# A change to a kernel

A Trainium2 kernel in Tile. Each change is traced through the code before it is run; then its result is given, and at the end why.

## The inputs

From the reference program:

~~~python
D_MODEL = 1024
BATCH = 1
SEQ = 1024
DEPTH = 1
MLA_HEADS = 8
MLA_Q_LORA = 256
MLA_KV_LORA = 128
MLA_NOPE = 64
MLA_ROPE = 32
MLA_V = 64
ROPE_THETA = 10000.0
Q_BLOCK = 128
GDN_HEADS = 4
GDN_DK = 128
GDN_DV = 128
GDN_CONV = 5
GDN_CHUNK = 64
D_FF = 4 * D_MODEL
EPS = 1e-6
MLA_WIDTH = MLA_HEADS * MLA_V
GDN_QK = GDN_HEADS * GDN_DK
GDN_WIDTH = GDN_HEADS * GDN_DV
GDN_QKV = 2 * GDN_QK + GDN_WIDTH
IN_SPLITS = (MLA_Q_LORA, MLA_KV_LORA, MLA_ROPE, GDN_QKV,
             GDN_HEADS, GDN_HEADS, GDN_HEADS, GDN_HEADS,
             GDN_WIDTH, D_MODEL, D_MODEL)
D_IN = (MLA_Q_LORA + MLA_KV_LORA + MLA_ROPE + GDN_QKV + 4 * GDN_HEADS
        + GDN_WIDTH + 2 * D_MODEL)
kernel_name = "hybrid_mla_gdn_gated_merge_encoder"
_drawn_inputs = setup_inputs
def setup_inputs(seed: int = 0) -> dict:
    key = jax.random.key(seed)
    ks = jax.random.split(key, 24)
    f32 = jnp.float32
    def nrm(k, shape, fan_in):
        return jax.random.normal(k, shape, f32) * (fan_in ** -0.5)
    def gain(k, shape):
        return 1.0 + 0.01 * jax.random.normal(k, shape, f32)
    x = jax.random.normal(ks[0], (BATCH, SEQ, D_MODEL), f32)
    offset = jax.random.randint(ks[1], (BATCH, 1), 0, 1024, dtype=jnp.int32)
    positions = (jnp.arange(SEQ, dtype=jnp.int32)[None, :] + offset).astype(jnp.int32)
    a_f = jax.random.uniform(ks[10], (DEPTH, GDN_HEADS), f32, 1.0, 16.0)
    a_b = jax.random.uniform(ks[11], (DEPTH, GDN_HEADS), f32, 1.0, 16.0)
    dt_f = jnp.exp(jax.random.uniform(ks[12], (DEPTH, GDN_HEADS), f32, math.log(1e-3), math.log(1e-1)))
    dt_b = jnp.exp(jax.random.uniform(ks[13], (DEPTH, GDN_HEADS), f32, math.log(1e-3), math.log(1e-1)))
    return {
        "x": x,
        "positions": positions,
        "norm1_w": gain(ks[2], (DEPTH, D_MODEL)),
        "w_in": nrm(ks[3], (DEPTH, D_MODEL, D_IN), D_MODEL),
        "q_norm_w": gain(ks[4], (DEPTH, MLA_Q_LORA)),
        "w_uq": nrm(ks[5], (DEPTH, MLA_Q_LORA, MLA_HEADS * (MLA_NOPE + MLA_ROPE)), MLA_Q_LORA),
        "kv_norm_w": gain(ks[6], (DEPTH, MLA_KV_LORA)),
        "w_ukv": nrm(ks[7], (DEPTH, MLA_KV_LORA, MLA_HEADS * (MLA_NOPE + MLA_V)), MLA_KV_LORA),
        "conv_w": nrm(ks[8], (DEPTH, GDN_CONV, GDN_QKV), GDN_CONV),
        "a_log_f": jnp.log(a_f),
        "dt_bias_f": dt_f + jnp.log(-jnp.expm1(-dt_f)),
        "a_log_b": jnp.log(a_b),
        "dt_bias_b": dt_b + jnp.log(-jnp.expm1(-dt_b)),
        "gdn_norm_w": gain(ks[9], (DEPTH, GDN_DV)),
        "w_proj_a": nrm(ks[14], (DEPTH, MLA_WIDTH, D_MODEL), MLA_WIDTH),
        "w_proj_b": nrm(ks[15], (DEPTH, GDN_WIDTH, D_MODEL), GDN_WIDTH),
        "w_out": nrm(ks[16], (DEPTH, D_MODEL, D_MODEL), D_MODEL),
        "norm2_w": gain(ks[17], (DEPTH, D_MODEL)),
        "w_ff1": nrm(ks[18], (DEPTH, D_MODEL, D_FF), D_MODEL),
        "w_ff2": nrm(ks[19], (DEPTH, D_FF, D_MODEL), D_FF),
        "final_norm_w": gain(ks[20], (D_MODEL,)),
    }
def setup_inputs(seed=0):
    import zlib
    import numpy as np
    out = dict(_drawn_inputs(seed))
    spreads = {}
    factors = {'norm1_w': 8.0,
     'q_norm_w': 29.255,
     'kv_norm_w': 32.392,
     'a_log_b': 4.549,
     'gdn_norm_w': 38.088,
     'norm2_w': 37.686,
     'final_norm_w': 35.236}
    for name, (base, spread) in spreads.items():
        noise = np.random.default_rng([zlib.crc32(name.encode()), seed]).standard_normal(out[name].shape)
        drawn = base * np.exp(spread * noise) if base else spread * noise
        out[name] = __import__('jax').numpy.asarray(drawn.astype(out[name].dtype))
    for name, factor in factors.items():
        out[name] = (out[name] * factor).astype(out[name].dtype)
    return out
~~~

## The kernel

This version passes the check below. Parts that the changes do not touch are left out, as marked.

~~~python
import math
from contextlib import ExitStack
import numpy as np
import concourse.bass as bass
import concourse.tile as tile
from concourse import mybir
from concourse._compat import with_exitstack
from concourse.masks import make_identity
F32 = mybir.dt.float32
F32R = mybir.dt.float32r
I32 = mybir.dt.int32
AF = mybir.ActivationFunctionType
ALU = mybir.AluOpType
AX = mybir.AxisListType
PSUM = bass.MemoryType.PSUM
DRAM = bass.MemoryType.DRAM
D = 1024
S = 1024
DFF = 4096
NH = 8
H = 4
C = 128
N = S // C
EPS = 1e-6
SCALE = 1.0 / math.sqrt(96.0)
GMIN = -120.0
MAGIC = 12582912.0
HALF = 512
ORDER = "kkkmrvGGklGtvSvvGsciiSigiigcSSgiQigQQiiQgQgQigQgiQqgigoggiKVKVViKgigogigzzqggzqKqzggV"
PIECES = tuple((i, i + 256) for i in range(0, S, 256))
K0 = 6
LEAD, LAG = 3, 2
VS, VS2 = (3, 4), (0, 1)
HQ = 0
NP = (4, 4, 4, 4, 3, 3, 2, 0)
NUNIT = 32
NFILL = 5
class Mem:
    def __init__(self, pool, tag, n):
        self.pool, self.tag, self.n = pool, tag, n
        self.live, self.k, self.peak = 0, 0, 0
    def alloc(self, r=False):
        self.live += 1
        self.k += 1
        self.peak = max(self.peak, self.live)
        assert self.live <= self.n, "no room"
        t = self.pool.tile([128, 1024], F32R if r else F32, tag=self.tag,
                           name=f"{self.tag}{self.k}", bufs=self.n)
        return Buf(self, t, r)
    def pair(self):
        return self.alloc(True), self.alloc(True)
class Buf:
    def __init__(self, mem, t, r):
        self.mem = mem
        self.r = t if r else None
        self.ap = t.bitcast(F32) if r else t
    def free(self):
        self.mem.live -= 1
def bc(ap, n):
    return ap.unsqueeze(2).to_broadcast([ap.shape[0], ap.shape[1], n])
def bcm(ap, n):
    return ap.unsqueeze(1).to_broadcast([ap.shape[0], n, ap.shape[1]])
@with_exitstack
def block_kernel(ctx: ExitStack, tc: tile.TileContext, xT, pos, cpar, gpar, w_in, w_uq, w_ukv,
                 w_proj, w_out, w_ff1, w_ff2, out):
    nc = tc.nc
    V, G, A, T = nc.vector, nc.gpsimd, nc.scalar, nc.tensor
    cp = ctx.enter_context(tc.tile_pool(name="cp", bufs=1))
    wp = ctx.enter_context(tc.tile_pool(name="wp", bufs=1))
    psA = ctx.enter_context(tc.tile_pool(name="psA", bufs=2, space=PSUM))
    psB = ctx.enter_context(tc.tile_pool(name="psB", bufs=4, space=PSUM))
    dr = ctx.enter_context(tc.tile_pool(name="dr", bufs=1, space=DRAM))
    up = ctx.enter_context(tc.tile_pool(name="up", bufs=1))
    mem, fill = Mem(up, "u", NUNIT), Mem(up, "f", NFILL)
    bp = ctx.enter_context(tc.tile_pool(name="bp", bufs=1))
    sp = ctx.enter_context(tc.tile_pool(name="sp", bufs=1))
    def big(name):
        return bp.tile([128, 4096], F32, tag="b", name=name)
    def pa(name):
        return psA.tile([128, 1024], F32, tag="A", name=name)
    def pb(name):
        return psB.tile([128, 512], F32, tag="B", name=name)
    ident = cp.tile([128, 128], F32, name="ident")
    make_identity(nc, ident)
    ones = cp.tile([128, 128], F32, name="ones")
    V.memset(ones, 1.0)
    par = cp.tile([128, cpar.shape[1]], F32, name="par")
    nc.sync.dma_start(par, cpar)
    gp = cp.tile([64, 2], F32, name="gp")
    nc.sync.dma_start(gp, gpar)
    N1, N2, NF, QN, KVN, GN, CW, FREQ, PHI = 0, 8, 16, 24, 26, 27, 28, 88, 89
    def pcol(i):
        return par[:, i:i + 1]
    eps_t = cp.tile([128, 4], F32, name="eps_t")
    V.memset(eps_t[:, 0:1], EPS)
    V.memset(eps_t[:, 1:2], 128.0 * EPS * EPS)
    V.memset(eps_t[:, 2:3], 1.0)
    def wtile(src, name):
        raw = wp.tile([128, 1024], F32, tag="wraw", name=f"{name}_r", bufs=3)
        nc.sync.dma_start(raw, src)
        hi = wp.tile([128, 1024], F32R, tag="whi", name=f"{name}_h", bufs=2)
        A.copy(hi, raw)
        lo = wp.tile([128, 1024], F32R, tag="wlo", name=f"{name}_l", bufs=2)
        V.tensor_tensor(lo, raw, hi.bitcast(F32), ALU.subtract)
        return hi, lo
    HS = [slice(0, HALF), slice(HALF, 2 * HALF)]
    def mm_pass(ps, w, x, start, stop):
        for sl in HS:
            T.matmul(ps[:, sl], w, x[:, sl], start=start, stop=stop)
    def mm3(ps, w, k0, xs):
        n = len(xs)
        for k, x in enumerate(xs):
            wk = w[0][:, (k0 + k) * 128:(k0 + k + 1) * 128]
            mm_pass(ps, wk, x[0].r, k == 0, False)
            mm_pass(ps, wk, x[1].r, False, False)
        for k, x in enumerate(xs):
            mm_pass(ps, w[1][:, (k0 + k) * 128:(k0 + k + 1) * 128], x[0].r, False, k == n - 1)
    def split(h, l, src, eng=V):
        A.copy(h.r, src)
        eng.tensor_tensor(l.r, src, h.ap, ALU.subtract)
    nosync = mybir.DependencyInfo(mybir.DependencyClass.NoSync, mybir.DependencyReason.DATA)
    def ln_exp_table(after):
        pre = A.preload_act_table_set("natural_log_exp_and_others")
        tc.add_manual_dep(pre.ins, after.ins.name, nosync, reason="table")
        def before(ins):
            tc.add_manual_dep(ins.ins, pre.ins.name, nosync, reason="table")
        return before
    def rsqrt(dst, ps, scale, eps, m, t, after=None):
        before = ln_exp_table(after) if after is not None else lambda ins: None
        before(A.activation(dst, ps, AF.Ln, bias=eps, scale=scale))
        A.activation(dst, dst, AF.Exp, scale=-0.5)
        A.activation(t, dst, AF.Square)
        A.activation(m, ps, AF.Identity, bias=eps, scale=scale)
        V.scalar_tensor_tensor(t, t, -0.5, m, ALU.mult, ALU.mult)
        V.scalar_tensor_tensor(dst, t, 1.5, dst, ALU.add, ALU.mult)
    cnt = [0]
    def half(name):
        cnt[0] += 1
        return sp.tile([128, 512], F32, tag="s", name=f"{name}{cnt[0]}", bufs=4)
    def rsqrt_bc(dst, ps, scale, eps, after=None):
        for i, sl in enumerate(HS):
            rsqrt(dst.ap[:, sl], ps[:, sl], scale, eps, half("m"), half("t"),
                  None if i else after)
    w0, xt = [], []
    nw = par[:, N1:N1 + 8]
    for k in range(8):
        if k < 2:
            raw = wp.tile([128, 1024], F32, tag="wraw", name=f"wi{k}_r", bufs=3)
            w0.append(raw)
            w3, src = (x.rearrange("p (k c) -> p k c", k=8) for x in (raw, w_in[k]))
            parts = (slice(0, 2), slice(2, 8))
            nc.sync.dma_start(w3[:, parts[0]], src[:, parts[0]])
        xt.append(mem.alloc())
        nc.sync.dma_start(xt[k].ap, xT[k * 128:(k + 1) * 128, :])
        if k < 2:
            nc.sync.dma_start(w3[:, parts[1]], src[:, parts[1]])
            for ks in parts:
                V.tensor_tensor(w3[:, ks], w3[:, ks], bc(nw[:, ks], 128), ALU.mult)
    pz = [pa("ps_z0"), pa("ps_z1")]
    for i, k in [(i, k) for k in range(K0) for i in range(2)] + \
            [(i, k) for i in range(2) for k in range(K0, 8)]:
        mm_pass(pz[i], w0[i][:, k * 128:(k + 1) * 128], xt[k].ap, k == 0, k == 7)
    psn = [pb("ps_n1a"), pb("ps_n1b")]
    acc = fill.alloc()
    for k in range(8):
        sq = acc if k == 0 else fill.alloc()
        last = A.activation(sq.ap, xt[k].ap, AF.Square)
# ... lines 168 to 176 left out
    r1 = fill.alloc()
# ... lines 178 to 182 left out
    for ps, z in zip(pz, zb):
# ... lines 184 to 192 left out
    def z_tile(i):
        if i < 2:
            return zb[i]
        w = wtile(w_in[i], f"wi{i}")
        ps = pa(f"ps_z{i}")
        mm3(ps, w, 0, xs)
        return ps
    def conv_tile(dst, i, ch, slow=False):
        z = z_tile(i)
        if slow:
# ... lines 203 to 206 left out
        A.activation(dst, z, AF.Copy, scale=pcol(c + 2))
# ... lines 208 to 216 left out
    kn = cp.tile([128, 32], F32, name="kn")
    d_ks = dr.tile([H, 128, 1024], F32, name="d_ks")
    d_vs = dr.tile([H, 128, 1024], F32, name="d_vs")
    kn_last, vl, vT, qT, Gv, OFv, ZF, ZB, tabs, wts = [], [], {}, {}, {}, {}, [], [], [], {}
    late = [None]
    def stack(src, h, dram):
        t = fill.alloc()
        for q in range(2):
            pst = pb(f"ps_st{h}_{q}")
            for n in range(4):
                o = (q * 4 + n) * C
                T.transpose(pst[:, n * C:(n + 1) * C], src.ap[:, o:o + C], ident)
            A.copy(t.ap[:, HS[q]], pst)
        A.dma_start(dram[h], t.ap)
        return t
    def s_k(h):
        conv_tile(kT[h].ap, h, 4 + h)
        t = stack(kT[h], h, d_ks)
        for n in range(N):
            ins = A.activation(t.ap[:, n * C:(n + 1) * C], t.ap[:, n * C:(n + 1) * C], AF.Square,
                               accum_out=kn[:, h * N + n:h * N + n + 1])
        t.free()
        kn_last[:] = [ins]
        if h == 1:
            r1.free()
            for t in xt:
                t.free()
    zm, d_misc = [], dr.tile([16, 1024], F32, name="d_misc")
    def s_m(_):
        ps = z_tile(4)
        zm.append(mem.alloc())
        A.copy(zm[0].ap, ps)
        G.dma_start(d_misc, zm[0].ap[0:16, :])
    (i_gc, i_be, i_r, i_kd, i_cw, i_br, i_a, i_b, i_c, i_s0, i_s1, i_s2) = range(12)
    sm = cp.tile([64, 4], F32, name="sm")
    rk = cp.tile([128, 64], F32, name="rk")
    rt = cp.tile([128, 64], F32, name="rt")
    st = cp.tile([128, 6, 64], F32, name="st")
    dg = cp.tile([64, 64], F32, name="dg")
    egl = cp.tile([128, 64], F32, name="egl")
    d_vl = dr.tile([4, 64, 128], F32, name="d_vl")
    sv = cp.tile([128, 3, 64], F32, name="sv")
    lo32, hi32, rev = slice(0, 32), slice(32, 64), slice(None, None, -1)
    def L(i, p=slice(0, 64), c=slice(None)):
        t = vl[i // 8]
        return t.ap.rearrange("p (q c) -> p q c", q=8)[p, i % 8, c]
# ... lines 263 to 267 left out
        ta, tb, tcc, hor = L(i_a), L(i_b), L(i_c), L(i_s0)
        V.tensor_scalar(ta, ta, gp[:, 0:1], None, ALU.add)
        V.scalar_tensor_tensor(tb, ta, -1.0, ta, ALU.mult, ALU.max)
        A.activation(tb, tb, AF.Exp, scale=-1.0)
# ... lines 272 to 295 left out
        A.activation(kd, gc, AF.Exp, scale=-1.0, bias=sm[:, 1:2])
# ... lines 297 to 321 left out
    d_rt = dr.tile([2, 128, 1024], F32, name="d_rt")
# ... lines 323 to 355 left out
    d_g = dr.tile([H, N, 2, 64, 64], F32, name="d_g")
    SYs = []
    def s_G(h):
        t = mem.alloc()
        for q in range(2):
            psg = pb(f"ps_g{h}_{q}")
            for n in range(4):
                kc = kT[h].ap[:, (q * 4 + n) * C:(q * 4 + n + 1) * C]
                T.matmul(psg[:, n * C:(n + 1) * C], kc, kc, start=True, stop=True)
            A.copy(t.ap[:, HS[q]], psg)
        Gv[h] = t.ap.rearrange("p (n c) -> p n c", n=N)
        for f in range(2):
            G.dma_start(d_g[h, :, f].rearrange("n a b -> a n b"),
                        Gv[h][f * 64:(f + 1) * 64, :, f * 64:(f + 1) * 64])
    def s_s(_):
        SY = big("SY")
# ... lines 372 to 389 left out
    d_kr = dr.tile([64, 1024], F32, name="d_kr")
    def s_t(_):
        krs = mem.alloc()
        G.tensor_tensor(zm[0].ap[q64], zm[0].ap[q64], ang[0].ap[q64], ALU.mult)
        A.copy(krs.ap[64:96, :], zm[0].ap[96:128, :])
        A.copy(krs.ap[96:128, :], zm[0].ap[64:96, :])
        G.tensor_tensor(krs.ap[q64], krs.ap[q64], zm[0].ap[q64], ALU.add)
        A.dma_start(d_kr, krs.ap[q64])
        for t in (ang[0], krs, zm[0]):
            t.free()
    def s_v(h):
        vT[h] = mem.alloc()
        conv_tile(vT[h].ap, 5 + h, 8 + h, slow=True)
    def s_S(h):
        stack(vT[h], h, d_vs).free()
        vT[h].free()
    d_x = dr.tile([128, 64, 64], F32, name="d_x")
# ... lines 407 to 421 left out
    d_z = dr.tile([20, 128, 1024], F32, name="d_z")
    def s_g(i):
        ps = z_tile(16 + i)
        t = fill.alloc()
        late[0] = A.activation(t.ap, ps, AF.Silu if i < 4 else AF.Sigmoid)
        A.dma_start(d_z[i], t.ap)
        t.free()
    d_q = dr.tile([NH, 128, 1024], F32, name="d_q")
    d_k = dr.tile([NH // 2, 128, 1024], F32, name="d_k")
    d_v = dr.tile([8, 128, 512], F32, name="d_v")
# ... lines 432 to 439 left out
        ps = pa(name)
# ... lines 441 to 456 left out
    def s_c(i):
        if i == 0:
            lat[0] = lora_norm(9, 2, 256, QN, "ps_cq")
        else:
            lat[1] = lora_norm(11, 1, 128, KVN, "ps_ck")[0]
# ... lines 462 to 477 left out
    def s_K(h):
        if h == 0:
            wts["k"] = wtile(w_ukv, "wkv")
        psk = pa(f"ps_kk{h}")
        mm3(psk, wts["k"], h, [lat[1]])
        t = fill.alloc()
        A.copy(t.ap, psk)
        A.dma_start(d_k[h], t.ap)
        t.free()
    def s_V(i):
        for kb in (2 * i, 2 * i + 1):
            ks = slice(kb * 128, (kb + 1) * 128)
            psv = pb(f"ps_vv{kb}")
            for j, (a, b) in enumerate(((0, 0), (0, 1), (1, 0))):
                T.matmul(psv, lat[1][a].r[:, ks], wts["k"][b][:, 512:1024], start=j == 0, stop=j == 2)
            t = half("v")
            A.copy(t, psv)
            A.dma_start(d_v[kb], t)
        if i == 3:
            for t in lat[1]:
                t.free()
# ... lines 499 to 503 left out
        for p0, b0, j0 in ((64, i * 16, 0), (0, 32 + i * 16, 64)):
# ... lines 505 to 517 left out
    lo, hi = slice(0, 64), slice(64, 128)
# ... lines 519 to 567 left out
    def s_q(h):
        qT[h] = mem.alloc()
        late[0] = conv_tile(qT[h].ap, 12 + h, h, slow=True)
# ... lines 571 to 573 left out
    seen = dict.fromkeys(steps, 0)
# ... lines 575 to 577 left out
    last = late[0]
# ... lines 579 to 581 left out
    KST, VST = [mem.alloc() for _ in range(H)], [mem.alloc() for _ in range(H)]
# ... lines 583 to 585 left out
    def nh(lst, n, h):
        return lst[h].ap[:, n * C:(n + 1) * C]
    KQ = []
# ... lines 589 to 601 left out
    OT = [mem.alloc().ap for _ in range(H)]
    state = [None, None]
    hsl = [slice(h * 128, (h + 1) * 128) for h in range(H)]
    prep = {}
# ... lines 606 to 611 left out
        src = d_gc.rearrange("(d h n) c -> d n h c", d=2, h=H)[d, n]
# ... lines 613 to 616 left out
        G.affine_select(out=arv, in_=arv, pattern=[[0, H], [sg, C]], base=0,
                        channel_multiplier=-sg, compare_op=ALU.is_ge, fill=-1e6)
# ... lines 619 to 627 left out
        prep[step, d] = t0, ar, qs
    def st_k(c):
        step, d, n, cs, cols = c["key"]
        c["t1"] = mem.alloc()
        c["R"], c["vn"] = c["t1"].ap[:, 0:512], c["t1"].ap[:, 512:1024]
        if step:
            pk = pb(f"ps_k{d}_{n}")
            for h in range(H):
                T.matmul(pk[:, hsl[h]], kT[h].ap[:, cs], state[d][:, hsl[h]], start=True, stop=True)
            for h in range(H):
                V.scalar_tensor_tensor(c["R"][:, hsl[h]], pk[:, hsl[h]],
                                       st[:, i_cw, cols[h]:cols[h] + 1], nh(VST, n, h),
                                       ALU.mult, ALU.add)
# ... lines 641 to 703 left out
    def attn_scores(h, qb):
        (qh, ql), (kh, kl) = qk[h]
        qsl = slice(qb * 128, (qb + 1) * 128)
        pss = pa(f"ps_s{h}_{qb}")
        for i, (a, b) in enumerate(((qh, kh), (qh, kl), (ql, kh))):
            for sl in HS:
                T.matmul(pss[:, sl], a.r[:, qsl], b.r[:, sl], start=i == 0, stop=i == 2)
        with tc.high_priority(30):
            sx = sp.tile([128, 2], F32, tag="sx", name=f"sx{h}_{qb}", bufs=6)
            V.tensor_reduce(sx[:, 0:1], pss, AX.X, ALU.max, negate=True)
            P = mem.alloc()
            A.activation(P.ap, pss, AF.Exp, bias=sx[:, 0:1], accum_out=sx[:, 1:2])
# ... lines 716 to 718 left out
        if qb == N - 1:
            for p in qk.pop(h):
                for t in p:
                    t.free()
    def attn_transpose(h, qb):
        qp, qq = divmod(qb, 2)
        if qq == 0:
            PTs[h, qp] = [mem.pair() for _ in range(2)]
        P = Ps.pop((h, qb))
        for kg in range(2):
            pt = pb(f"ps_pt{h}_{qb}_{kg}")
            for k in range(4):
                ko = (kg * 4 + k) * 128
# ... lines 732 to 734 left out
            hv, hf_, lv = (x.rearrange("p (k c) -> p k c", k=4)[:, :, qq * 128:(qq + 1) * 128]
                           for x in (hh.r, hh.ap, ll.r))
            A.copy(hv, p3)
            V.tensor_tensor(lv, p3, hf_, ALU.subtract)
        P.free()
    def attn_out(h, qp):
        nope, rope = slice(0, 64), slice(64, 128)
        if h % 2:
            nope, rope = rope, nope
        PT = PTs.pop((h, qp))
        pso = pb(f"ps_pv{h}_{qp}")
        for kg in range(2):
            for k in range(4):
                kb = kg * 4 + k
                for i in range(2):
                    T.matmul(pso[:, 0:256], VC[kb].r[:, h * 128:(h + 1) * 128],
                             PT[kg][i].r[:, k * 256:(k + 1) * 256],
                             start=kb == 0 and i == 0, stop=kb == 7 and i == 1)
            for t in PT[kg]:
                t.free()
        tmp = sp.tile([128, 256], F32, tag="so", name=f"so{h}_{qp}", bufs=2)
        A.copy(tmp[nope], pso[rope, 0:256])
        V.tensor_tensor(OA[h // 2][nope, qp * 256:(qp + 1) * 256], pso[nope, 0:256],
                        tmp[nope], ALU.add)
    d_s = dr.tile([H, 128, 1024], F32, name="d_s")
    def spill_q():
        for h in range(H):
            A.activation(qT[h].ap, qT[h].ap, AF.Square, scale=128.0 * math.sqrt(EPS))
            nc.sync.dma_start(d_s[h], qT[h].ap)
            qT[h].free()
    VC = []
    spare = (("whi", 2), ("wlo", 2), ("wraw", 3))
    def load_v(i):
        raw = wp.tile([128, 1024], F32, tag="wraw", name=f"vr{i}", bufs=3)
        nc.sync.dma_start(raw.rearrange("p (b c) -> p b c", b=2),
                          d_v[2 * i:2 * i + 2].rearrange("b p c -> p b c"))
        for kb in (2 * i, 2 * i + 1):
            if kb < 3:
                t = wp.tile([128, 1024], F32R, tag=spare[kb][0], name=f"vc{kb}", bufs=spare[kb][1])
                t = Buf(mem, t, True)
            else:
                t = mem.alloc(True)
            VC.append(t)
            p4 = raw[:, (kb % 2) * 512:(kb % 2 + 1) * 512].rearrange("p (e t v) -> p e t v", t=2, v=64)
            v5, f5 = (x.rearrange("p (e t c) -> p e t c", t=2, c=128) for x in (t.r, t.ap))
            for t, eng in ((0, G), (1, V)):
                hs, ls = slice(t * 64, t * 64 + 64), slice(64 - t * 64, 128 - t * 64)
                A.copy(v5[:, :, t, hs], p4[:, :, t, :])
                eng.tensor_tensor(v5[:, :, t, ls], p4[:, :, t, :], f5[:, :, t, hs], ALU.subtract)
    before = ln_exp_table(last)
    for d in range(2):
        scan_prep(0, d)
    for step in range(N):
# ... lines 788 to 791 left out
        for d in range(2):
            n = step if d == 0 else N - 1 - step
            cc.append({"key": (step, d, n, slice(n * C, (n + 1) * C),
                               [d * 32 + h * N + n for h in range(H)])})
        for i, f in enumerate((st_k, st_v, st_s, st_o)):
            for c in cc:
                f(c)
            if i == 1 and step + 1 < N:
                for d in range(2):
                    scan_prep(step + 1, d)
            if i == 3 and step in VS:
                load_v(VS.index(step))
            if i == 3 and step + 2 == N:
                for t in KQ[1:3]:
                    t.free()
                for _ in load_head(0):
                    pass
            if i == 1 and step + 1 == N:
                for qb in range(LEAD):
                    attn_scores(0, qb)
# ... lines 812 to 815 left out
    def delta_norm(h):
        o = OT[h]
        t1, r = fill.alloc(), fill.alloc()
        nc.sync.dma_start(t1.ap, d_s[h])
        A.activation(r.ap, o, AF.Square)
        V.tensor_tensor(t1.ap, t1.ap, r.ap, ALU.add)
        yield
        ps = [pb(f"ps_on{h}{i}") for i in range(2)]
        for i, sl in enumerate(HS):
            T.matmul(ps[i], ones, t1.ap[:, sl], start=True, stop=True)
        yield
        for i, sl in enumerate(HS):
            rsqrt(r.ap[:, sl], ps[i], 1.0 / 128.0, eps_t[:, 1:2], half("m"), half("t"))
            yield
        nc.sync.dma_start(t1.ap, d_z[h])
# ... lines 831 to 839 left out
    OA = [OAb[:, i * 1024:(i + 1) * 1024] for i in range(4)]
    items = [(h, qb) for h in range(NH) for qb in range(N)]
    heads = [load_head(1)]
    oab = []
    def split_oa():
        for i in range(2):
            oab.append(mem.pair())
            for sl in HS:
                split_part(i, sl, G)
                yield
    def split_part(i, sl, eng=V):
        a, b = oab[i]
        A.copy(a.r[:, sl], OA[i][:, sl])
        eng.tensor_tensor(b.r[:, sl], OA[i][:, sl], a.ap[:, sl], ALU.subtract)
    for i in range(len(items) + LAG):
        if i + LEAD < len(items):
            h, qb = items[i + LEAD]
            attn_scores(h, qb)
            if qb == HQ and h:
                heads.append(load_head(h + 1) if h + 1 < NH else split_oa())
            if (h, qb) == (NH - 1, 6):
                wp0 = wtile(w_proj[0], "wp0")
        if i in VS2:
            load_v(2 + VS2.index(i))
        if i < len(items):
            attn_transpose(*items[i])
        if i >= LAG and items[i - LAG][1] % 2:
            h, qb = items[i - LAG]
            attn_out(h, qb // 2)
            if h == NH - 1:
                if qb == 5:
                    for src in OA[2:]:
                        oab.append(mem.pair())
                    split_part(2, slice(0, 1024))
                    split_part(3, slice(0, 768))
                elif qb == 7:
                    split_part(3, slice(768, 1024))
        if heads and next(heads[0], heads) is heads:
            heads.pop(0)
    assert not heads
    for t in VC[3:]:
        t.free()
    norms = [p for h in range(H) for p in [delta_norm(h)] * 6]
    part, mg = [], []
    for i in range(2):
        for m in range(8):
            if m % 2 == 0:
                w = wtile(w_proj[i * 4 + m // 2], f"wp{i}_{m}") if i + m else wp0
            sg = fill.alloc()
            nc.sync.dma_start(sg.ap, d_z[4 + i * 8 + m])
            ps = pa(f"ps_p{m}_{i}")
            mm3(ps, w, m % 2 * 4, oab[i * 4:i * 4 + 4])
            if i == 0:
                part.append(mem.alloc())
                with tc.high_priority(200):
                    V.tensor_tensor(part[m].ap, ps, sg.ap, ALU.mult)
                for p in norms[:NP[m]]:
                    next(p, None)
                del norms[:NP[m]]
            else:
                with tc.high_priority(200):
                    V.tensor_tensor(sg.ap, ps, sg.ap, ALU.mult)
                V.tensor_tensor(sg.ap, sg.ap, part[m].ap, ALU.add)
                part[m].free()
                mg.append(mem.pair())
                split(*mg[m], sg.ap)
            sg.free()
        for a, b in oab[i * 4:i * 4 + 4]:
            a.free()
            b.free()
    YB = big("YB")
    Y = [YB[:, i * 1024:(i + 1) * 1024] for i in range(4)] + [fill.alloc().ap for _ in range(4)]
    x2 = []
    xsq = fill.alloc()
    for m in range(8):
        w = wtile(w_out[m], f"wo{m}")
        nc.sync.dma_start(Y[m], xT[m * 128:(m + 1) * 128, :])
        ps = pa(f"ps_w{m}")
        mm3(ps, w, 0, mg)
        V.tensor_tensor(Y[m], ps, Y[m], ALU.add)
        for hf in range(2):
            sl = slice(hf * HALF, (hf + 1) * HALF)
            if m == 0:
                A.activation(xsq.ap[:, sl], Y[m][:, sl], AF.Square)
            else:
                sq = half("q")
                A.activation(sq, Y[m][:, sl], AF.Square)
                V.tensor_tensor(xsq.ap[:, sl], xsq.ap[:, sl], sq, ALU.add)
        a, b = mem.pair()
        A.activation(a.r, Y[m], AF.Copy, scale=pcol(N2 + m))
        V.scalar_tensor_tensor(b.r, Y[m], pcol(N2 + m), a.ap, ALU.mult, ALU.subtract)
        x2.append((a, b))
    for a, b in mg:
        a.free()
        b.free()
    r2 = xsq
    def norm2():
        for sl in HS:
            ps = pb("ps_n2")
            T.matmul(ps, ones, xsq.ap[:, sl], start=True, stop=True)
            rsqrt(r2.ap[:, sl], ps, 1.0 / D, eps_t[:, 0:1], half("m"), half("t"))
    NG = 8
    us = {}
    def ff1(g):
        us[g] = []
        for i in range(4):
            f = g * 4 + i
            w = wtile(w_ff1[f], f"w1_{f}")
            ps = pa(f"ps_f{f}")
            mm3(ps, w, 0, x2)
            if f == 0:
                norm2()
            a, b = mem.pair()
            for hf in range(2):
                sl = slice(hf * HALF, (hf + 1) * HALF)
                t = half("t")
                V.scalar_tensor_tensor(t, ps[:, sl], 0.0, r2.ap[:, sl], ALU.max, ALU.mult)
                A.activation(a.r[:, sl], t, AF.Square)
                V.tensor_tensor(t, t, t, ALU.mult)
                V.tensor_tensor(b.r[:, sl], t, a.ap[:, sl], ALU.subtract)
            us[g].append((a, b))
    def ff2(g):
        for mp in range(4):
            w = wtile(w_ff2[g * 4 + mp], f"w2_{g}_{mp}")
            for mm in range(2):
                m = mp * 2 + mm
                ps = pa(f"ps_y{g}_{m}")
                mm3(ps, w, mm * 4, us[g])
                V.tensor_tensor(Y[m], ps, Y[m], ALU.add)
        for a, b in us[g]:
            a.free()
            b.free()
    for g in range(NG):
        ff1(g)
        if g:
            ff2(g - 1)
    for a, b in x2:
        a.free()
        b.free()
    r2.free()
    w2 = []
    for mp in range(4):
        raw = wp.tile([128, 1024], F32, tag="wraw", name=f"w2_{NG - 1}_{mp}r", bufs=3)
        nc.sync.dma_start(raw, w_ff2[(NG - 1) * 4 + mp])
        a, b = mem.pair()
        split(a, b, raw)
        w2.append((a.r, b.r))
    xsq, r3 = mem.alloc(), mem.alloc()
    def finish(sl, n):
        ps = pb(f"ps_n3{n}")
        T.matmul(ps[:, 0:n], ones, xsq.ap[:, sl], start=True, stop=True)
        rsqrt(r3.ap[:, sl], ps[:, 0:n], 1.0 / D, eps_t[:, 0:1], half("m")[:, 0:n], half("t")[:, 0:n])
        for m in range(8):
            if m % 2 == 0:
                yield
            V.scalar_tensor_tensor(Y[m][:, sl], Y[m][:, sl], pcol(NF + m), r3.ap[:, sl],
                                   ALU.mult, ALU.mult)
            nc.sync.dma_start(out[m * 128:(m + 1) * 128, sl], Y[m][:, sl])
    rest = iter(())
    for t0, t1 in PIECES:
        sl, n = slice(t0, t1), t1 - t0
        for m in range(8):
            wh, wl = w2[m // 2]
            ps = pb(f"ps_y{m}_{t0}")
            for j, (w, i) in enumerate(((wh, 0), (wh, 1), (wl, 0))):
                for k in range(4):
                    o = ((m % 2) * 4 + k) * 128
                    x = us[NG - 1][k][i].r
                    T.matmul(ps[:, 0:n], w[:, o:o + 128], x[:, sl], start=j + k == 0,
                             stop=j == 2 and k == 3)
            V.tensor_tensor(Y[m][:, sl], ps[:, 0:n], Y[m][:, sl], ALU.add)
            if m == 0:
                A.activation(xsq.ap[:, sl], Y[m][:, sl], AF.Square)
            else:
                sq = half("q")
                A.activation(sq[:, 0:n], Y[m][:, sl], AF.Square)
                (G if m < 6 else V).tensor_tensor(xsq.ap[:, sl], xsq.ap[:, sl], sq[:, 0:n], ALU.add)
            if m > 1:
                next(rest, None)
        rest = finish(sl, n)
    for _ in rest:
        pass
def _blocks(w, kt=8):
    k, m = w.shape
    return np.ascontiguousarray(w.reshape(k // 128, 128, m // 128, 128).transpose(2, 1, 0, 3)
                                .reshape(m // 128, 128, k))
def _layout(i):
    f = np.float32
    a = {}
    a["xT"] = np.ascontiguousarray(np.asarray(i["x"])[0].T)
    a["pos"] = np.ascontiguousarray(np.asarray(i["positions"])[0])
    j = np.arange(0, 32, 2, dtype=f)
    inv = (f(1.0) / np.power(f(10000.0), j / f(32.0))).astype(f)
    cpar = np.zeros((128, 92), f)
    cpar[:, 0:8] = np.asarray(i["norm1_w"])[0].reshape(8, 128).T
    cpar[:, 8:16] = np.asarray(i["norm2_w"])[0].reshape(8, 128).T
    cpar[:, 16:24] = np.asarray(i["final_norm_w"]).reshape(8, 128).T
    cpar[:, 24:26] = np.asarray(i["q_norm_w"])[0].reshape(2, 128).T
    cpar[:, 26] = np.asarray(i["kv_norm_w"])[0]
    cpar[:, 27] = np.asarray(i["gdn_norm_w"])[0]
    cpar[:, 28:88] = np.asarray(i["conv_w"])[0].T.reshape(12, 128, 5).transpose(1, 0, 2).reshape(128, 60)
    cpar[64:128, 88] = np.tile(inv, 4)
    cpar[64:96, 89] = math.pi / 2
    cpar[96:112, 89] = math.pi
    a["cpar"] = cpar
    gpar = np.empty((64, 2), f)
    for c, (n0, n1) in enumerate((("dt_bias_f", "dt_bias_b"), ("a_log_f", "a_log_b"))):
        gpar[:, c] = np.repeat(np.concatenate([np.asarray(i[n0])[0], np.asarray(i[n1])[0]]), N)
    a["gpar"] = gpar
    w = np.asarray(i["w_in"])[0]
    misc = np.zeros((D, 128), f)
    misc[:, 0:16] = w[:, 1952:1968]
    misc[:, 64:96] = w[:, 384:416]
    misc[:, 96:112] = w[:, 400:416]
    misc[:, 112:128] = w[:, 384:400]
    a["w_in"] = _blocks(np.concatenate(
        [w[:, 928:1440], misc, w[:, 1440:1952], w[:, 0:384], w[:, 416:928], w[:, 1968:4528]], 1))
    uq = np.asarray(i["w_uq"])[0]
    cols = []
    for h in range(NH):
        o = uq[:, h * 96:(h + 1) * 96]
        nope, r1, r2 = o[:, 0:64], o[:, 64:80], o[:, 80:96]
        cols += [r1, r2, r2, r1, nope] if h % 2 else [nope, r1, r2, r2, r1]
    a["w_uq"] = np.ascontiguousarray(_blocks(np.concatenate(cols, 1)).reshape(2, 4, 128, 256)
                                     .transpose(0, 2, 1, 3).reshape(2, 128, 1024))
    ukv = np.asarray(i["w_ukv"])[0].reshape(128, NH, 2, 64)
    a["w_ukv"] = np.ascontiguousarray(ukv.transpose(0, 2, 1, 3).reshape(128, 1024))
    wp = [_blocks(np.asarray(i[n])[0]).reshape(4, 2, 128, 512) for n in ("w_proj_a", "w_proj_b")]
    a["w_proj"] = np.concatenate(wp).transpose(0, 2, 1, 3).reshape(8, 128, 1024)
    a["w_out"] = _blocks(np.asarray(i["w_out"])[0])
    a["w_ff1"] = _blocks(np.asarray(i["w_ff1"])[0])
    f2 = np.asarray(i["w_ff2"])[0].reshape(8, 4, 128, 4, 2, 128)
    a["w_ff2"] = np.ascontiguousarray(f2.transpose(0, 3, 2, 4, 1, 5).reshape(32, 128, 1024))
    return {k: np.ascontiguousarray(v) for k, v in a.items()}
_ORDER = ["xT", "pos", "cpar", "gpar", "w_in", "w_uq", "w_ukv", "w_proj", "w_out", "w_ff1", "w_ff2"]
def kernel(**inputs):
    import concourse.bacc as bacc
    from concourse.bass_utils import run_bass_kernel_spmd
    arrays = _layout(inputs)
    nc = bacc.Bacc("TRN2", target_bir_lowering=False, num_devices=1)
    args = [nc.dram_tensor(n, arrays[n].shape, mybir.dt.from_np(arrays[n].dtype),
                           kind="ExternalInput").ap() for n in _ORDER]
    out = nc.dram_tensor("outT", (D, S), F32, kind="ExternalOutput").ap()
    with tile.TileContext(nc) as tc:
        block_kernel(tc, *args, out)
    r = run_bass_kernel_spmd(nc, [arrays], core_ids=[0])
    return np.ascontiguousarray(r.results[0]["outT"].T)[None]
~~~

## The check

Each version is built for the chip and then run in the instruction-level simulator with its race detector on. The run must end, and the outputs must be finite and agree with the reference within bounds. A version can fail by a data race, a semaphore race, a deadlock, NaN or inf, wrong values, a read of memory that it has not written, or a refusal by the build. The simulator fills memory that was never written with NaN and refuses most reads of bytes that still belong to an earlier tile. Tile gives a tile its slot at its first write; tiles of one tag take their slots in the order in which the code first writes them, while other ready work may be reordered; a deadlock over slots is found when the kernel is built. The race detector takes semaphore waits and drains, with what follows from them, as order. Queue order serves between TensorE's matmuls and transposes, except in the row-tile case below; on another engine it does not order a compute instruction's write after an earlier compute instruction's read, whatever the distance. It also counts as data races, when nothing orders them, two engines on one PSUM bank and 32-partition quadrant, reads included; two matmuls from different row tiles of one tiling mode into one bank and quadrant; and two Pool instructions in which different Q7 cores both read or both write the same 16 partitions, the cores being counted from each operand's start partition. A wait on an engine's compute instruction covers its earlier compute instructions. Most reads of SBUF or PSUM bytes last written under another tensor's name are refused, padding included.

## Change 1, to the kernel above

~~~diff
--- before.py
+++ after.py
@@ -62,7 +62,7 @@
     return ap.unsqueeze(1).to_broadcast([ap.shape[0], n, ap.shape[1]])
 @with_exitstack
 def block_kernel(ctx: ExitStack, tc: tile.TileContext, xT, pos, cpar, gpar, w_in, w_uq, w_ukv,
-                 w_proj, w_out, w_ff1, w_ff2, out):
+                 w_proj, w_out, w_ff1, w_ff2, w_ff2t, out):
     nc = tc.nc
     V, G, A, T = nc.vector, nc.gpsimd, nc.scalar, nc.tensor
     cp = ctx.enter_context(tc.tile_pool(name="cp", bufs=1))
@@ -98,9 +98,9 @@
     def wtile(src, name):
         raw = wp.tile([128, 1024], F32, tag="wraw", name=f"{name}_r", bufs=3)
         nc.sync.dma_start(raw, src)
-        hi = wp.tile([128, 1024], F32R, tag="whi", name=f"{name}_h", bufs=2)
+        hi = wp.tile([128, 1024], F32R, tag="ws", name=f"{name}_h", bufs=4)
         A.copy(hi, raw)
-        lo = wp.tile([128, 1024], F32R, tag="wlo", name=f"{name}_l", bufs=2)
+        lo = wp.tile([128, 1024], F32R, tag="ws", name=f"{name}_l", bufs=4)
         V.tensor_tensor(lo, raw, hi.bitcast(F32), ALU.subtract)
         return hi, lo
     HS = [slice(0, HALF), slice(HALF, 2 * HALF)]
@@ -763,7 +763,7 @@
             nc.sync.dma_start(d_s[h], qT[h].ap)
             qT[h].free()
     VC = []
-    spare = (("whi", 2), ("wlo", 2), ("wraw", 3))
+    spare = (("ws", 4), ("ws", 4), ("wraw", 3))
     def load_v(i):
         raw = wp.tile([128, 1024], F32, tag="wraw", name=f"vr{i}", bufs=3)
         nc.sync.dma_start(raw.rearrange("p (b c) -> p b c", b=2),
@@ -909,8 +909,38 @@
             b.free()
     YB = big("YB")
     Y = [YB[:, i * 1024:(i + 1) * 1024] for i in range(4)] + [fill.alloc().ap for _ in range(4)]
-    x2 = []
+    LT, RT = HS
+    XT = [[None] * 8 for _ in range(4)]
     xsq = fill.alloc()
+    def operand(src, scale=None):
+        t = mem.alloc(True)
+        if scale is None:
+            A.copy(t.r[:, LT], src)
+            V.tensor_tensor(t.r[:, RT], src, t.ap[:, LT], ALU.subtract)
+        else:
+            A.activation(t.r[:, LT], src, AF.Copy, scale=scale)
+            V.scalar_tensor_tensor(t.r[:, RT], src, scale, t.ap[:, LT], ALU.mult, ALU.subtract)
+        return t
+    t1s = {}
+    def x_even(j):
+        y, n = Y[2 * j], pcol(N2 + 2 * j)
+        XT[j][1] = operand(y[:, LT], n)
+        t1s[j] = half("t1")
+        V.tensor_tensor(t1s[j], y[:, RT], y[:, LT], ALU.subtract)
+        A.activation(t1s[j], t1s[j], AF.Copy, scale=n)
+        XT[j][5] = operand(t1s[j])
+    def x_odd(j):
+        y0, y1, n0, n1 = Y[2 * j], Y[2 * j + 1], pcol(N2 + 2 * j), pcol(N2 + 2 * j + 1)
+        XT[j][2] = operand(y1[:, LT], n1)
+        XT[j][3] = operand(y1[:, RT], n1)
+        t2, t3 = t1s.pop(j), half("t3")
+        V.scalar_tensor_tensor(t2, y1[:, RT], n1, t2, ALU.mult, ALU.subtract)
+        XT[j][6] = operand(t2)
+        A.activation(t3, y0[:, RT], AF.Copy, scale=n0)
+        V.scalar_tensor_tensor(t3, y1[:, RT], n1, t3, ALU.mult, ALU.subtract)
+        XT[j][7] = operand(t3)
+        V.scalar_tensor_tensor(t2, y1[:, LT], n1, t2, ALU.mult, ALU.subtract)
+        XT[j][4] = operand(t2)
     for m in range(8):
         w = wtile(w_out[m], f"wo{m}")
         nc.sync.dma_start(Y[m], xT[m * 128:(m + 1) * 128, :])
@@ -925,62 +955,235 @@
                 sq = half("q")
                 A.activation(sq, Y[m][:, sl], AF.Square)
                 V.tensor_tensor(xsq.ap[:, sl], xsq.ap[:, sl], sq, ALU.add)
-        a, b = mem.pair()
-        A.activation(a.r, Y[m], AF.Copy, scale=pcol(N2 + m))
-        V.scalar_tensor_tensor(b.r, Y[m], pcol(N2 + m), a.ap, ALU.mult, ALU.subtract)
-        x2.append((a, b))
+        if m < 4:
+            (x_odd if m % 2 else x_even)(m // 2)
     for a, b in mg:
         a.free()
         b.free()
+    x_even(2)
+    x_even(3)
+    x_odd(2)
+    x_odd(3)
     r2 = xsq
     def norm2():
         for sl in HS:
             ps = pb("ps_n2")
             T.matmul(ps, ones, xsq.ap[:, sl], start=True, stop=True)
             rsqrt(r2.ap[:, sl], ps, 1.0 / D, eps_t[:, 0:1], half("m"), half("t"))
-    NG = 8
-    us = {}
-    def ff1(g):
-        us[g] = []
-        for i in range(4):
-            f = g * 4 + i
-            w = wtile(w_ff1[f], f"w1_{f}")
-            ps = pa(f"ps_f{f}")
-            mm3(ps, w, 0, x2)
-            if f == 0:
-                norm2()
-            a, b = mem.pair()
-            for hf in range(2):
-                sl = slice(hf * HALF, (hf + 1) * HALF)
-                t = half("t")
-                V.scalar_tensor_tensor(t, ps[:, sl], 0.0, r2.ap[:, sl], ALU.max, ALU.mult)
-                A.activation(a.r[:, sl], t, AF.Square)
-                V.tensor_tensor(t, t, t, ALU.mult)
-                V.tensor_tensor(b.r[:, sl], t, a.ap[:, sl], ALU.subtract)
-            us[g].append((a, b))
-    def ff2(g):
-        for mp in range(4):
-            w = wtile(w_ff2[g * 4 + mp], f"w2_{g}_{mp}")
-            for mm in range(2):
-                m = mp * 2 + mm
-                ps = pa(f"ps_y{g}_{m}")
-                mm3(ps, w, mm * 4, us[g])
-                V.tensor_tensor(Y[m], ps, Y[m], ALU.add)
-        for a, b in us[g]:
-            a.free()
-            b.free()
-    for g in range(NG):
-        ff1(g)
-        if g:
-            ff2(g - 1)
-    for a, b in x2:
-        a.free()
-        b.free()
+    BANK = {1: 0, 6: 0, 7: 0, 4: 0, 5: 1, 3: 1, 2: 2}
+    FIRST, FINAL = (1, 5, 2), (4, 3, 2)
+    USUAL, EARLY = (1, 2, 6, 5, 7, 3, 4), (1, 5, 2, 3, 6, 7, 4)
+    class Visit:
+        def __init__(self, name, order, raw, xops, done):
+            self.name, self.order, self.raw, self.xops, self.done = name, order, raw, xops, done
+            self.g = len(xops)
+            self.n = self.g * 128
+            self.r = self.sums = self.banks = None
+            self.w = {}
+        def load(self):
+            self.r = []
+            for i in range(2):
+                t = wp.tile([128, 2, self.n], F32, tag="wraw", name=f"{self.name}_r{i}", bufs=3)
+                nc.sync.dma_start(t, self.raw[i])
+                self.r.append(t)
+        def blocks(self):
+            (a11, a21), (a12, a22) = [(t[:, 0], t[:, 1]) for t in self.r]
+            s3, s2, s1, s4 = (half(f"s{i}")[:, 0:self.n] for i in (3, 2, 1, 4))
+            G.tensor_tensor(s3, a11, a21, ALU.subtract)
+            G.tensor_tensor(s2, a22, s3, ALU.subtract)
+            G.tensor_tensor(s1, a21, a22, ALU.add)
+            G.tensor_tensor(s4, a12, s2, ALU.subtract)
+            self.sums = {1: a11, 2: a12, 3: s4, 4: a22, 5: s1, 6: s2, 7: s3}
+        def prep(self, i):
+            if self.sums is None:
+                self.blocks()
+            t = wp.tile([128, 2, self.n], F32R, tag="ws", name=f"{self.name}_w{i}", bufs=4)
+            src = self.sums[i]
+            A.copy(t[:, 0], src)
+            V.tensor_tensor(t[:, 1], src, t[:, 0].bitcast(F32), ALU.subtract)
+            self.w[i] = t
+        def product(self, i):
+            if self.banks is None:
+                p = pa(f"ps_a{self.name}")
+                self.banks = [p[:, LT], p[:, RT], pb(f"ps_d{self.name}")]
+            w, ps = self.w.pop(i), self.banks[BANK[i]]
+            n = 0
+            for a, b in ((0, 0), (0, 1), (1, 0)):
+                for k in range(self.g):
+                    T.matmul(ps, w[:, a, k * 128:(k + 1) * 128], self.xops[k][i].r[:, HS[b]],
+                             start=n == 0 and i in FIRST, stop=n == 3 * self.g - 1,
+                             skip_group_check=True)
+                    n += 1
+            self.done(i, ps)
+    def run(visits, each=lambda: None):
+        seq = [(v, i) for v in visits for i in v.order]
+        ahead = 3
+        for n in range(-ahead, len(seq)):
+            if n + ahead < len(seq):
+                v, i = seq[n + ahead]
+                if i == v.order[0]:
+                    q = visits.index(v)
+                    if v.r is None:
+                        v.load()
+                    if q + 1 < len(visits):
+                        nxt = visits[q + 1]
+                if i == v.order[3] and visits.index(v) + 1 < len(visits):
+                    visits[visits.index(v) + 1].load()
+                v.prep(i)
+            if n >= 0:
+                v, i = seq[n]
+                each(v, i)
+                v.product(i)
+    NP1 = 16
+    d_u = dr.tile([NP1, 2, 128, 1024], F32, name="d_u")
+    def ff1_done(j):
+        sa, sb, ua, ub = (mem.alloc() for _ in range(4))
+        s = {1: sa.ap[:, LT], 6: sa.ap[:, RT], 7: sb.ap[:, LT], 5: sb.ap[:, RT]}
+        u = {2: ua.ap[:, LT], 3: ua.ap[:, RT], 4: ub.ap[:, LT], 5: ub.ap[:, RT]}
+        seen, bank = set(), []
+        def act(t, src, half_):
+            V.scalar_tensor_tensor(t, src, 0.0, r2.ap[:, half_], ALU.max, ALU.mult)
+            A.activation(t, t, AF.Square)
+        def done(i, ps):
+            seen.add(i)
+            if i in s:
+                A.copy(s[i], ps)
+            if i == 2:
+                V.tensor_tensor(u[2], s[1], ps, ALU.add)
+                act(u[2], u[2], LT)
+            if i == 3:
+                bank.append(ps)
+            if i in (3, 6) and {3, 6} <= seen:
+                V.tensor_tensor(u[3], s[6], bank[0], ALU.add)
+                act(u[3], u[3], RT)
+            if i == 4:
+                act(u[4], ps, LT)
+            if i in (5, 7) and {5, 7} <= seen:
+                V.tensor_tensor(u[5], s[7], s[5], ALU.add)
+                act(u[5], u[5], RT)
+            if {2, 3, 6} <= seen and i in (2, 3, 6):
+                A.dma_start(d_u[j, 0], ua.ap)
+            if len(seen) == 7:
+                A.dma_start(d_u[j, 1], ub.ap)
+                for t in (sa, sb, ua, ub):
+                    t.free()
+        return done
+    state1 = [False]
+    def each1(v, i):
+        if v.name == "f0" and i == v.order[1] and not state1[0]:
+            state1[0] = True
+            norm2()
+    class Lazy:
+        def __init__(self, make):
+            self.make, self.f = make, None
+        def __call__(self, i, ps):
+            if self.f is None:
+                self.f = self.make()
+            self.f(i, ps)
+    run([Visit(f"f{j}", USUAL if j else EARLY, [w_ff1[j, q].rearrange("p (a c) -> p a c", a=2) for q in range(2)],
+               XT, Lazy(lambda j=j: ff1_done(j))) for j in range(NP1)], each1)
+    for xt_ in XT:
+        for t in xt_[1:]:
+            t.free()
     r2.free()
+    NP2 = 14
+    UT = {}
+    def u_prep(j):
+        r0, r1, ta, tb = (mem.alloc() for _ in range(4))
+        nc.sync.dma_start(r0.ap, d_u[j, 0])
+        nc.sync.dma_start(r1.ap, d_u[j, 1])
+        b11, b12, b21, b22 = r0.ap[:, LT], r0.ap[:, RT], r1.ap[:, LT], r1.ap[:, RT]
+        t1, t2, t3, t4 = ta.ap[:, LT], ta.ap[:, RT], tb.ap[:, LT], tb.ap[:, RT]
+        UT[j] = [None] * 8
+        G.tensor_tensor(t1, b12, b11, ALU.subtract)
+        G.tensor_tensor(t2, b22, t1, ALU.subtract)
+        G.tensor_tensor(t3, b22, b12, ALU.subtract)
+        G.tensor_tensor(t4, b21, t2, ALU.subtract)
+        for i, src in ((1, b11), (2, b21), (6, t2), (5, t1), (7, t3), (3, b22), (4, t4)):
+            UT[j][i] = operand(src)
+            yield
+        for t in (r0, r1, ta, tb):
+            t.free()
+    PLAN = [(0, 0, 0, 0), (0, 1, 0, 0), (1, 2, 0, 1), (1, 3, 0, 1), (2, 0, 1, 2)]
+    left = {0: 3, 1: 1, 2: 2, 3: 2}
+    for j in range(3, NP2 - 2):
+        for m in {0: (1,), 1: (2, 3), 2: (0,)}[j % 3]:
+            PLAN.append((j, m, left[m], j))
+            left[m] = j + 1
+    for m in range(4):
+        if m in (0, 1) and left[m] < NP2 - 2:
+            PLAN.append((NP2 - 3, m, left[m], NP2 - 3))
+            left[m] = NP2 - 2
+    for m in range(4):
+        PLAN.append((NP2 - 1, m, left[m], NP2 - 1))
+    def ff2_done(m):
+        y0, y1 = Y[2 * m], Y[2 * m + 1]
+        to = {1: (y0, LT), 2: (y0, LT), 6: (y0, RT), 5: (y1, RT), 7: (y1, RT), 3: (y0, RT),
+              4: (y1, LT)}
+        def done(i, ps):
+            y, sl = to[i]
+            V.tensor_tensor(y[:, sl], ps, y[:, sl], ALU.add)
+        return done
+    uses = {}
+    for q, (_, m, j0, j1) in enumerate(PLAN):
+        for j in range(j0, j1 + 1):
+            uses[j] = q
+    preps, nextj = [], [0]
+    def need(j):
+        while nextj[0] <= j or preps:
+            if not preps:
+                preps.append(u_prep(nextj[0]))
+                nextj[0] += 1
+            if next(preps[0], preps) is preps:
+                preps.pop()
+    class Pairs:
+        def __init__(self, j0, j1):
+            self.j = range(j0, j1 + 1)
+        def __len__(self):
+            return len(self.j)
+        def __getitem__(self, k):
+            return UT[self.j[k]]
+    LIVE = 4
+    cur = [None]
+    freed = set()
+    def each2(v, i):
+        q = v.q
+        if i == v.order[0]:
+            if q:
+                for j in [j for j, last in uses.items() if last < q and j not in freed]:
+                    freed.add(j)
+                    for t in UT[j][1:]:
+                        t.free()
+            need(PLAN[q][0])
+        if not preps and nextj[0] < NP2 and nextj[0] - len(freed) < LIVE:
+            preps.append(u_prep(nextj[0]))
+            nextj[0] += 1
+        for _ in range(2):
+            if preps and next(preps[0], preps) is preps:
+                preps.pop()
+    vs = []
+    for q, (_, m, j0, j1) in enumerate(PLAN):
+        src = w_ff2[m].rearrange("p (a c) -> p a c", a=4)[:, :, j0 * 128:(j1 + 1) * 128]
+        v = Visit(f"y{q}", USUAL, [src[:, 0:2], src[:, 2:4]], Pairs(j0, j1), ff2_done(m))
+        v.q = q
+        vs.append(v)
+    run(vs, each2)
+    for j in UT:
+        if j not in freed:
+            for t in UT[j][1:]:
+                t.free()
+    ul = []
+    for f in range(4):
+        raw = mem.alloc()
+        nc.sync.dma_start(raw.ap, d_u[NP2 + f // 2, f % 2])
+        a, b = mem.pair()
+        split(a, b, raw.ap)
+        raw.free()
+        ul.append((a, b))
     w2 = []
     for mp in range(4):
-        raw = wp.tile([128, 1024], F32, tag="wraw", name=f"w2_{NG - 1}_{mp}r", bufs=3)
-        nc.sync.dma_start(raw, w_ff2[(NG - 1) * 4 + mp])
+        raw = wp.tile([128, 1024], F32, tag="wraw", name=f"w2_{mp}r", bufs=3)
+        nc.sync.dma_start(raw, w_ff2t[mp])
         a, b = mem.pair()
         split(a, b, raw)
         w2.append((a.r, b.r))
@@ -1004,7 +1207,7 @@
             for j, (w, i) in enumerate(((wh, 0), (wh, 1), (wl, 0))):
                 for k in range(4):
                     o = ((m % 2) * 4 + k) * 128
-                    x = us[NG - 1][k][i].r
+                    x = ul[k][i].r
                     T.matmul(ps[:, 0:n], w[:, o:o + 128], x[:, sl], start=j + k == 0,
                              stop=j == 2 and k == 3)
             V.tensor_tensor(Y[m][:, sl], ps[:, 0:n], Y[m][:, sl], ALU.add)
@@ -1067,11 +1270,14 @@
     wp = [_blocks(np.asarray(i[n])[0]).reshape(4, 2, 128, 512) for n in ("w_proj_a", "w_proj_b")]
     a["w_proj"] = np.concatenate(wp).transpose(0, 2, 1, 3).reshape(8, 128, 1024)
     a["w_out"] = _blocks(np.asarray(i["w_out"])[0])
-    a["w_ff1"] = _blocks(np.asarray(i["w_ff1"])[0])
-    f2 = np.asarray(i["w_ff2"])[0].reshape(8, 4, 128, 4, 2, 128)
-    a["w_ff2"] = np.ascontiguousarray(f2.transpose(0, 3, 2, 4, 1, 5).reshape(32, 128, 1024))
+    f1 = np.asarray(i["w_ff1"])[0].reshape(4, 2, 128, 16, 2, 128)
+    a["w_ff1"] = f1.transpose(3, 1, 2, 4, 0, 5).reshape(16, 2, 128, 1024)
+    f2 = np.asarray(i["w_ff2"])[0]
+    a["w_ff2"] = f2.reshape(16, 2, 128, 4, 2, 128).transpose(3, 2, 1, 4, 0, 5).reshape(4, 128, 8192)
+    f2 = f2[3584:].reshape(4, 128, 4, 2, 128)
+    a["w_ff2t"] = f2.transpose(2, 1, 3, 0, 4).reshape(4, 128, 1024)
     return {k: np.ascontiguousarray(v) for k, v in a.items()}
-_ORDER = ["xT", "pos", "cpar", "gpar", "w_in", "w_uq", "w_ukv", "w_proj", "w_out", "w_ff1", "w_ff2"]
+_ORDER = ["xT", "pos", "cpar", "gpar", "w_in", "w_uq", "w_ukv", "w_proj", "w_out", "w_ff1", "w_ff2", "w_ff2t"]
 def kernel(**inputs):
     import concourse.bacc as bacc
     from concourse.bass_utils import run_bass_kernel_spmd
~~~

### Trace

1. Hunks in order.
- Signature and `_ORDER`: new input `w_ff2t`.
- `wtile` and `spare`: tags "whi" (2) and "wlo" (2) merge into "ws" (4), same bytes.
- `operand`, `x_even`, `x_odd`: `XT[j][1..7]`, one `mem` tile each (hi in LT, lo in RT), plus `half` tiles of tag "s" (bufs=4).
- W_out loop: `x2` replaced by calls for m<4, the rest after `mg` is freed.
- `Visit`, `run`, `ff1_done`: seven products per visit into `pa` halves and one `pb`; tags "wraw", "ws", "s"; spill to DRAM `d_u`.
- `u_prep`, `PLAN`, `each2`: second layer for pairs 0..13.
- Tail: `ul` loaded from `d_u[14..15]`, `w2` from `w_ff2t`.
- `_layout`: new weight layouts.

2. `Mem` count (`assert self.live <= self.n`, NUNIT=32), W_out stage. The allocations in the left-out parts cannot be counted from the printed lines. The passing code holds `mg` (16) and `x2` (16) at m=7, which is 32, so the base is 0. New: 16 + 2 + 5 + 2 + 5 = 30 at m=3. After `mg` is freed 14 remain, and 14 more give 28. `ff1_done` adds 4: 32, which the assert admits. The four are freed at `len(seen) == 7`, before the next `Lazy` call. No overflow.

3. Count in ff2. XT is freed, base 0. `LIVE = 4` allows prep of a fourth pair beside three: 21 + 4 temporaries + 7 = 32. Can `need` exceed that? PLAN[q][0] by trip: q0 0, q2 1, q4 2, q5 (3,1,1,3), q6 (4,2,2,4), q7 (4,3,2,4), q8 (5,0,3,5), q9 (6,1,4,6). Last uses: pair 0 at q4, pair 1 at q5, pair 2 at q7, pair 3 at q8. At q5 pair 0 is freed and pairs 1..3 are needed; at q6 pair 1 is freed, pairs 2..4; at q8 pairs 3..5. At the end j=11 gives (11,0,9,11), left = {0:12, 1:10, 2:11, 3:11}; the fix-up adds (11,1,10,11); the final visits span 12..13, 12..13, 11..13, 11..13. Spans are at most 3, so n ≤ 384 fits `half[:, 0:n]`. Tail: 8 + 8 + 2 plus one raw. Counts hold.

4. Tag "s" in `x_even`/`x_odd`. `x_even(2)`, `x_even(3)` hold two t1 tiles, `x_odd(2)` adds t3: three of four. The readers are `operand` calls needing `mem` slots that the `mg` matmuls release. No cycle.

5. Tag "wraw" (3). Each visit holds two raws. The next visit loads at `v.order[3]`: r0' takes the third slot, r1' waits for r0 or r1 of this visit. r1 (a12, a22) is last read by `prep(4)`; r0 by `prep(1)` and the GpSimd sums, so r0 frees early. No stall lasts.

6. Tag "ws" (4) with `ahead = 3`. Before product n the preps n..n+3 are written: four tiles, each released by its product. This fits exactly.

7. Does tag "s" suffice at visit f0? `blocks()` runs at the first prep and writes s3, s2, s1, s4: all four slots. Order EARLY = (1,5,2,3,6,7,4). Last readers: s1 by `prep(5)`, s4 by `prep(3)`, s2 by `prep(6)` and the s4 sum, s3 by `prep(7)`. Trips:
- n=-3..-1: prep 1, 5, 2. s1 is free after prep 5.
- n=0: prep 3 (fourth "ws" slot), freeing s4; product 1 frees one "ws".
- n=1: prep 6, freeing s2; then `each1` fires at `i == v.order[1]` and runs `norm2()`.
`norm2` first half writes t (`A.activation(t, dst, AF.Square)`) then m, into the slots of s1 and s4. The second half takes the slot of s2 and the slots the first half releases. None of these needs a product later than 1. `r2` is first read by `act` in `done(2)` at n=2, after `norm2` in program order. PSUM: `pb` holds `ps_df0` and two `ps_n2`, three of four. No cycle here.

8. Next visit's `blocks()`: runs at prep seq[7], trip n=4, after prep seq[6] (i=4) at n=3; prep 7 at n=2 released s3. All four slots are releasable by then. With USUAL the last sum reader is `prep(3)` at position 5, also earlier.

9. Algebra. The matmul gives C = A·B with A blocks over (output tile, k tile). ff1 layout: `f1` axes (j, kin, p, pair, o, c) transposed to (pair, kin, p, o, j, c), so raw[0] = (a11, a21), raw[1] = (a12, a22), with j at `k*128`. That matches the unpacking. Sums: S3=a11−a21, S2=a22−S3=a21+a22−a11, S1=a21+a22, S4=a12−S2, as in Winograd. T1=b12−b11 (index 5), T2=b22−T1 (6), T3=b22−b12 (7), index 4 = b21−T2 = −T4, index 2 = b21, 3 = b22, 1 = b11. Then C11=P1+P2, C12=P1+P6+P5+P3, C22=P1+P6+P7+P5, C21=P1+P6+P7+P4' with the sign folded in.

10. Banks in ff1. Bank 0 accumulates 1, 6, 7, 4; bank 1 takes 5, 3; bank 2 takes 2. `start` is set for i in FIRST=(1,5,2), each the first on its own full bank in both orders. Snapshots: s[1]=P1, s[6]=P1+P6, s[7]=P1+P6+P7, s[5]=P5. u[2]=s[1]+P2; u[3]=s[6]+(P5+P3); u[4]=bank 0 after 4; u[5]=s[7]+s[5]. All four are right. In EARLY, 3 precedes 6, so u[3] is formed at `done(6)` from `bank[0]`; bank 1 gets no later write. `stop=True` between products: the Trainium skill ("PSUM — Partial Sum Buffer") states that `last_mm` has no effect and a synchronised mid-group read is allowed; `skip_group_check=True` is passed. `A.copy(s[5], ps)` and the later vector read of bank 1 are separated by product 3, which waits on the copy.

11. Banks in ff2. `ff2_done` adds the running bank at each product. y0 LT: i=1 adds P1, i=2 adds P2: right. y0 RT: i=6 adds P1+P6, i=3 adds P5+P3: right. y1 RT: i=5 adds P5, i=7 adds P1+P6+P7: right. y1 LT: i=4 adds the full bank 0: right. USUAL has 1, 6, 7, 4 and 5, 3 in the needed order. Layout: `f2` axes (j, kin, p, m, o, c) to (m, p, kin, o, j, c); `a=4` gives (kin, o) with 2048 columns; `src[:, 0:2]` is kin=0. The tail covers rows 3584.. = pairs 14, 15, with `ul[f]` = tile 28+f, and `w_ff2t` columns `(mm*4+k)*128` match `o`.

12. `d_u` writes. `ua` is stored once {2,3,6} are seen, after both acts in the same `done` call; `ub` at the seventh product, 4, by which u[5] is written. All 16×2 slices are written before `u_prep` reads them, on one Tile-tracked DRAM tile.

13. Operands. GpSimd touches only SBUF (raws, "s", `mem`), all from partition 0, so each core stays on its own partitions. Vector ops take one PSUM input. In `operand`, `prep` and the tail's `split` calls, F32R tiles are written by ACT and DVE as F32R, never by DMA. `operand` writes both halves before use. When n<512, only `[0:n]` of each "s" tile is written and read. `t1s[j]` in place and `t2` reuse follow their readers under Tile's dependencies.

14. Merged "ws" in attention: `vc0`, `vc1` hold two slots, `wp0` hi and lo take the other two: four, provided `wts["k"]` has been released after `s_V`, which precedes `load_v`. Weight tiles held together in left-out steps now share a pool of the same total; those lines are left out.

15. Precision. The block sums add a few fp32 roundings and some cancellation; the three-term hi/lo product is kept. The error should grow by a small factor only.

16. Weighing. No certain fault was found. Pools "s", "ws" and `mem` run exactly full, so a slot deadlock is the main residual risk, with tolerance second. The riskiest new access is the mid-group read `A.copy(s[i], ps)` of bank 0, with Tile ordering the next product behind the copy. The version is expected to pass.

Verdict before the run: it passes the check (chance of passing: 66 in 100).

### Result

The version passed the check.

## Why change 1 passed

A near version read memory that it had not written, or went out of bounds:

~~~text
RuntimeError: Attempt to read data for sbuf tensor u397_8369 (id: 914) accessed memory that's potentially conflicting with
  - u361_7595 (line 47, id: 808)
~~~

From that version to this one:

~~~diff
--- before.py
+++ after.py
@@ -1041,5 +1041,5 @@
         s = {1: sa.ap[:, LT], 6: sa.ap[:, RT], 7: sb.ap[:, LT], 5: sb.ap[:, RT]}
         u = {2: ua.ap[:, LT], 3: ua.ap[:, RT], 4: ub.ap[:, LT], 5: ub.ap[:, RT]}
-        seen = set()
+        seen, bank = set(), []
         def act(t, src, half_):
             V.scalar_tensor_tensor(t, src, 0.0, r2.ap[:, half_], ALU.max, ALU.mult)
@@ -1053,5 +1053,7 @@
                 act(u[2], u[2], LT)
             if i == 3:
-                V.tensor_tensor(u[3], s[6], ps, ALU.add)
+                bank.append(ps)
+            if i in (3, 6) and {3, 6} <= seen:
+                V.tensor_tensor(u[3], s[6], bank[0], ALU.add)
                 act(u[3], u[3], RT)
             if i == 4:
@@ -1060,5 +1062,5 @@
                 V.tensor_tensor(u[5], s[7], s[5], ALU.add)
                 act(u[5], u[5], RT)
-            if {2, 3} <= seen and i in (2, 3):
+            if {2, 3, 6} <= seen and i in (2, 3, 6):
                 A.dma_start(d_u[j, 0], ua.ap)
             if len(seen) == 7:
~~~

The tightest spot is `done` in `ff1_done`, which serves two product orders. `u[3]` needs `s[6]`, the half `sa.ap[:, RT]`, and only `A.copy(s[i], ps)` at i=6 writes it. In `USUAL` (1,2,6,5,7,3,4), 6 precedes 3. Visit f0 uses `EARLY` (1,5,2,3,6,7,4), where 3 precedes 6.

The deciding rule comes from the code and the message: a half must be written under its own tile's name before it is read, and Tile cannot order a read behind a write traced later.

The near version ran `V.tensor_tensor(u[3], s[6], ps, ALU.add)` under `if i == 3:`, so in f0 it read `s[6]` unwritten. The message does not name the variable; `u397_8369` is likely `sa` of f0, and `u361_7595` the earlier `mem` tile in that slot.

This version keeps the bank with `bank.append(ps)` and adds only under `if i in (3, 6) and {3, 6} <= seen:`, after the copy (in the same call in f0, in an earlier call under `USUAL`). `BANK` sends only 5 and 3 to bank 1, so `bank[0]` still holds P5+P3 at `done(6)`. The store moves with it: `{2, 3, 6} <= seen` holds the DMA of `ua` until `u[3]` is written. The old condition beside the new sum would, in f0, store `ua` with its right half unwritten (not run). The pass is a simulator result only.

On a chip. No chip run of this version is shown, and a pass in the simulator leaves that open.

The trace in hindsight. The forecast was right. Step 10 decided it, "`u[3]` is formed at `done(6)` from `bank[0]`", with step 12 for the store of `ua`; step 16 ranked another access as riskiest.

Step 3 is false in two places. "pair 0 at q4": q4 is (2,0,1,2) and spans pairs 1..2, so the last use of pair 0 is q3, (1,3,0,1). "At q5 pair 0 is freed": `last < q` frees it at q4. The peak of 32 stands. Step 12 is false in one detail: "both acts in the same `done` call". Only the `act` on `u[3]` shares the call with the store; the `act` on `u[2]` runs earlier, in `done(2)`, so the store still follows both.

Step 14 rested on left-out lines, step 10 on unseen handling of `skip_group_check=True`, and step 15 on a guess. The run settles the slot-deadlock and tolerance doubts for this check.

To carry over. When one callback serves more than one product order, walk every order and check that each snapshot it reads has been written earlier in that order. Any store of the result must wait on the same set of products.
